# Attention loop rebuilt as a three-deep software pipeline, with the loads and fill work moved to new trips

A Trainium2 kernel in Tile, reviewed for correctness before it was run.

## The reference

~~~python
import math
import jax, jax.numpy as jnp
from jax import lax
import numpy as np
D_MODEL = 1024
BATCH = 1
SEQ = 1024
DEPTH = 2
A_WIDTH = D_MODEL // 4
A_GROUPS = 4
A_KERNEL = 31
B_HEADS = 4
B_HEAD_DIM = D_MODEL // 16
B_WIDTH = B_HEADS * 2 * B_HEAD_DIM
C_WIDTH = D_MODEL // 4
C_HEADS = 4
C_HEAD_DIM = C_WIDTH // C_HEADS
CHUNK = 128
MIX_WIDTH = A_WIDTH + B_WIDTH + C_WIDTH
IN_WIDTH = 2 * A_WIDTH + 3 * B_WIDTH + 2 * C_WIDTH
FFN_DIM = ((8 * D_MODEL // 3 + 127) // 128) * 128
FFN_KERNEL = 3
ROPE_THETA = 10000.0
ATTN_BLOCK = 128
LN_EPS = 1e-5
DEEPNORM_ALPHA = (2 * DEPTH) ** 0.25
DEEPNORM_BETA = (8 * DEPTH) ** -0.25
kernel_name = "hybrid_conv_diffattn_gmlp_deepnorm"
def layer_norm(x, g, b):
    xf = x.astype(jnp.float32)
    mu = jnp.mean(xf, axis=-1, keepdims=True)
    var = jnp.mean(jnp.square(xf - mu), axis=-1, keepdims=True)
    return ((xf - mu) * lax.rsqrt(var + LN_EPS) * g + b).astype(x.dtype)
def group_norm_channels(x, g, b, groups):
    shp = x.shape
    xf = x.astype(jnp.float32).reshape(shp[:-1] + (groups, shp[-1] // groups))
    mu = jnp.mean(xf, axis=-1, keepdims=True)
    var = jnp.mean(jnp.square(xf - mu), axis=-1, keepdims=True)
    y = ((xf - mu) * lax.rsqrt(var + LN_EPS)).reshape(shp)
    return (y * g + b).astype(x.dtype)
def rms_norm(x, g):
    xf = x.astype(jnp.float32)
    y = xf * lax.rsqrt(jnp.mean(jnp.square(xf), axis=-1, keepdims=True) + LN_EPS)
    return (y * g).astype(x.dtype)
def causal_dwconv(x, w, b):
    k = w.shape[0]
    y = lax.conv_general_dilated(
        x, w[:, None, :].astype(x.dtype), window_strides=(1,), padding=[(k - 1, 0)],
        dimension_numbers=("NWC", "WIO", "NWC"), feature_group_count=x.shape[-1])
    return y + b
def rope_tables(positions):
    inv_freq = 1.0 / (ROPE_THETA ** (jnp.arange(0, B_HEAD_DIM, 2, dtype=jnp.float32) / B_HEAD_DIM))
    ang = positions.astype(jnp.float32)[..., None] * inv_freq
    ang = jnp.concatenate([ang, ang], axis=-1)
    return jnp.cos(ang), jnp.sin(ang)
def apply_rope(x, cos, sin):
    half = x.shape[-1] // 2
    rot = jnp.concatenate([-x[..., half:], x[..., :half]], axis=-1)
    return (x.astype(jnp.float32) * cos + rot.astype(jnp.float32) * sin).astype(x.dtype)
def conformer_conv(z, conv_w, conv_b, gn_g, gn_b):
    a, g = jnp.split(z, 2, axis=-1)
    y = a * jax.nn.sigmoid(g)
    y = causal_dwconv(y, conv_w, conv_b)
    y = group_norm_channels(y, gn_g, gn_b, A_GROUPS)
    return jax.nn.silu(y)
def diff_attention(q, k, v, lam_p, subln_g, cos, sin, lam_init):
    bsz, seq = q.shape[0], q.shape[1]
    q = q.reshape(bsz, seq, B_HEADS, 2, B_HEAD_DIM)
    k = k.reshape(bsz, seq, B_HEADS, 2, B_HEAD_DIM)
    v = v.reshape(bsz, seq, B_HEADS, 2 * B_HEAD_DIM)
    cb, sb = cos[:, :, None, None, :], sin[:, :, None, None, :]
    q = apply_rope(q, cb, sb).transpose(0, 2, 3, 1, 4)
    k = apply_rope(k, cb, sb).transpose(0, 2, 3, 1, 4)
    v = v.transpose(0, 2, 1, 3)
    lp = lam_p.astype(jnp.float32)
    lam = jnp.exp(jnp.sum(lp[0] * lp[1])) - jnp.exp(jnp.sum(lp[2] * lp[3])) + lam_init
    scale = B_HEAD_DIM ** -0.5
    outs = []
    for i in range(seq // ATTN_BLOCK):
        q0 = i * ATTN_BLOCK
        end = q0 + ATTN_BLOCK
        qb = q[:, :, :, q0:end]
        kb = k[:, :, :, :end]
        vb = v[:, :, :end]
        s = jnp.einsum("bhmqd,bhmkd->bhmqk", qb, kb).astype(jnp.float32) * scale
        mask = jnp.arange(end)[None, :] <= (q0 + jnp.arange(ATTN_BLOCK))[:, None]
        p = jax.nn.softmax(jnp.where(mask, s, -jnp.inf), axis=-1)
        a = p[:, :, 0] - lam * p[:, :, 1]
        outs.append(jnp.einsum("bhqk,bhke->bhqe", a.astype(vb.dtype), vb))
    o = jnp.concatenate(outs, axis=2)
    o = (rms_norm(o, subln_g) * (1.0 - lam_init)).astype(v.dtype)
    return o.transpose(0, 2, 1, 3).reshape(bsz, seq, B_WIDTH)
def chunked_spatial_gating(z, ln_g, ln_b, w_sp, b_sp):
    bsz, seq = z.shape[0], z.shape[1]
    z = jax.nn.gelu(z, approximate=False)
    u, v = jnp.split(z, 2, axis=-1)
    v = layer_norm(v, ln_g, ln_b)
    v = v.reshape(bsz, seq // CHUNK, CHUNK, C_HEADS, C_HEAD_DIM)
    w = jnp.where(jnp.tril(jnp.ones((CHUNK, CHUNK), dtype=bool)), w_sp, 0)
    sv = jnp.einsum("hts,bnshd->bnthd", w, v) + b_sp.T[None, None, :, :, None]
    return u * sv.reshape(bsz, seq, C_WIDTH)
def conv_ffn(h, w_up, b_up, conv_w, conv_b, w_down, b_down):
    up = causal_dwconv(h @ w_up + b_up, conv_w, conv_b)
    g, val = jnp.split(up, 2, axis=-1)
    return (jax.nn.silu(g) * val) @ w_down + b_down
def setup_inputs(seed: int = 0) -> dict:
    key = jax.random.key(seed)
    ks = jax.random.split(key, 32)
    f32 = jnp.float32
    nrm = lambda k, shp, s: jax.random.normal(k, shp, f32) * s
    L, D, F = DEPTH, D_MODEL, FFN_DIM
    offset = jax.random.randint(ks[2], (BATCH, 1), 0, 1024, dtype=jnp.int32)
    return {
        "x": nrm(ks[0], (BATCH, SEQ, D), 1.0),
        "c": nrm(ks[1], (BATCH, D), 1.0),
        "positions": offset + jnp.arange(SEQ, dtype=jnp.int32)[None, :],
        "w_ada": nrm(ks[3], (L, D, 6 * D), 0.1 * D ** -0.5),
        "b_ada": nrm(ks[4], (L, 6 * D), 0.01),
        "w_in": nrm(ks[5], (L, D, IN_WIDTH), D ** -0.5),
        "b_in": nrm(ks[6], (L, IN_WIDTH), 0.02),
        "conv_a_w": nrm(ks[7], (L, A_KERNEL, A_WIDTH), A_KERNEL ** -0.5),
        "conv_a_b": nrm(ks[8], (L, A_WIDTH), 0.02),
        "gn_a_g": 1.0 + nrm(ks[9], (L, A_WIDTH), 0.02),
        "gn_a_b": nrm(ks[10], (L, A_WIDTH), 0.02),
        "lam_p": nrm(ks[11], (L, 4, B_HEAD_DIM), 0.1),
        "subln_g": 1.0 + nrm(ks[12], (L, 2 * B_HEAD_DIM), 0.02),
        "ln_c_g": 1.0 + nrm(ks[13], (L, C_WIDTH), 0.02),
        "ln_c_b": nrm(ks[14], (L, C_WIDTH), 0.02),
        "w_sp": nrm(ks[15], (L, C_HEADS, CHUNK, CHUNK), 0.5 * CHUNK ** -0.5),
        "b_sp": 1.0 + nrm(ks[16], (L, C_HEADS, CHUNK), 0.02),
        "w_out": nrm(ks[17], (L, MIX_WIDTH, D), DEEPNORM_BETA * MIX_WIDTH ** -0.5),
        "b_out": nrm(ks[18], (L, D), 0.02),
        "w_up": nrm(ks[19], (L, D, 2 * F), D ** -0.5),
        "b_up": nrm(ks[20], (L, 2 * F), 0.02),
        "conv_f_w": nrm(ks[21], (L, FFN_KERNEL, 2 * F), FFN_KERNEL ** -0.5),
        "conv_f_b": nrm(ks[22], (L, 2 * F), 0.02),
        "w_down": nrm(ks[23], (L, F, D), DEEPNORM_BETA * F ** -0.5),
        "b_down": nrm(ks[24], (L, D), 0.02),
        "ln_g": 1.0 + nrm(ks[25], (L, 2, D), 0.02),
        "ln_b": nrm(ks[26], (L, 2, D), 0.02),
    }
def reference(x, c, positions, w_ada, b_ada, w_in, b_in, conv_a_w, conv_a_b, gn_a_g, gn_a_b,
              lam_p, subln_g, ln_c_g, ln_c_b, w_sp, b_sp, w_out, b_out, w_up, b_up,
              conv_f_w, conv_f_b, w_down, b_down, ln_g, ln_b):
    cos, sin = rope_tables(positions)
    c_act = jax.nn.silu(c)
    splits = [2 * A_WIDTH, 2 * A_WIDTH + B_WIDTH, 2 * A_WIDTH + 2 * B_WIDTH,
              2 * A_WIDTH + 3 * B_WIDTH]
    for l in range(DEPTH):
        lam_init = 0.8 - 0.6 * math.exp(-0.3 * l)
        mod = (c_act @ w_ada[l] + b_ada[l])[:, None, :]
        sh1, sc1, g1, sh2, sc2, g2 = jnp.split(mod, 6, axis=-1)
        h = x * (1.0 + sc1) + sh1
        z = h @ w_in[l] + b_in[l]
        z_a, z_q, z_k, z_v, z_c = jnp.split(z, splits, axis=-1)
        y_a = conformer_conv(z_a, conv_a_w[l], conv_a_b[l], gn_a_g[l], gn_a_b[l])
        y_b = diff_attention(z_q, z_k, z_v, lam_p[l], subln_g[l], cos, sin, lam_init)
        y_c = chunked_spatial_gating(z_c, ln_c_g[l], ln_c_b[l], w_sp[l], b_sp[l])
        y = jnp.concatenate([y_a, y_b, y_c], axis=-1) @ w_out[l] + b_out[l]
        x = layer_norm(DEEPNORM_ALPHA * x + (1.0 + g1) * y, ln_g[l, 0], ln_b[l, 0])
        h = x * (1.0 + sc2) + sh2
        y = conv_ffn(h, w_up[l], b_up[l], conv_f_w[l], conv_f_b[l], w_down[l], b_down[l])
        x = layer_norm(DEEPNORM_ALPHA * x + (1.0 + g2) * y, ln_g[l, 1], ln_b[l, 1])
    return x
_first_inputs = setup_inputs
def setup_inputs(seed=0):
    import zlib
    import numpy as np
    out = dict(_first_inputs(seed))
    spreads = {}
    factors = {'conv_a_b': 8.0,
     'gn_a_g': 8.0,
     'gn_a_b': 8.0,
     'subln_g': 8.0,
     'ln_c_g': 8.0,
     'ln_c_b': 8.0,
     'b_sp': 8.0,
     'b_up': 6.148,
     'conv_f_b': 6.543}
    for name, (base, spread) in spreads.items():
        noise = np.random.default_rng([zlib.crc32(name.encode()), seed]).standard_normal(out[name].shape)
        drawn = base * np.exp(spread * noise) if base else spread * noise
        out[name] = __import__('jax').numpy.asarray(drawn.astype(out[name].dtype))
    for name, factor in factors.items():
        out[name] = (out[name] * factor).astype(out[name].dtype)
    return out
_narrow_inputs = setup_inputs
def setup_inputs(seed=0):
    out = dict(_narrow_inputs(seed))
    wider = {'gn_a_g': 4.77,
     'gn_a_b': 4.42,
     'subln_g': 3.54,
     'ln_c_g': 12.0,
     'ln_c_b': 12.0,
     'b_sp': 5.9,
     'b_out': 5.97}
    for name, times in wider.items():
        mean = out[name].mean()
        out[name] = (mean + times * (out[name] - mean)).astype(out[name].dtype)
    return out
_drawn_inputs = setup_inputs
def setup_inputs(seed=0):
    import zlib
    import numpy as np
    out = dict(_drawn_inputs(seed))
    spreads = {}
    factors = {}
    for name, (base, spread) in spreads.items():
        noise = np.random.default_rng([zlib.crc32(name.encode()), seed]).standard_normal(out[name].shape)
        drawn = base * np.exp(spread * noise) if base else spread * noise
        out[name] = __import__('jax').numpy.asarray(drawn.astype(out[name].dtype))
    for name, factor in factors.items():
        out[name] = (out[name] * factor).astype(out[name].dtype)
    return out
~~~

## The kernel before

This version passed the check below.

Parts that the change does not touch are left out, as marked.

~~~python
import math
from collections import deque
from itertools import chain
from contextlib import ExitStack, nullcontext
import numpy as np
import concourse.bass as bass
import concourse.tile as tile
from concourse import mybir
from concourse.masks import make_identity
F32 = mybir.dt.float32
F32R = mybir.dt.float32r
BF16 = mybir.dt.bfloat16
I32 = mybir.dt.int32
AF = mybir.ActivationFunctionType
ALU = mybir.AluOpType
AX = mybir.AxisListType
P = 128
D = 1024
S = 1024
L = 2
KT = D // P
NT = S // P
FF = 2816
NF = FF // P
EPS = 1e-5
ALPHA = (2 * L) ** 0.25
NEG = -1.0e30
KA = (0, 1, 6, 7)
PC = {}
def _pc(name, n, off=[0]):
    PC[name] = off[0]
    off[0] += n
for _n, _w in (("bada", 48), ("bin", 20), ("caw", 62), ("cab", 2), ("gng", 2), ("gnb", 2), ("subg", 1), ("bsp", 4),
               ("bup", 44), ("cfw", 132), ("cfb", 44), ("lng", 16), ("lnb", 16),
               ("bout", 8), ("bdn", 8)):
    _pc(_n, _w)
NPC = PC["bdn"] + 8
ZT = {"a": 0, "g": 2, "q": 4, "k": 8}
class Trunk:
    def __init__(self, ctx, tc, a):
        self.tc, self.nc, self.a = tc, tc.nc, a
        self.bufs = {"Xa": 2, "Xb": 2, "Xc": 4, "Ya": 8, "Yb": 4, "Yc": 4, "Ra": 4, "Rb": 4, "tmp": 4, "raw": 3, "rows": 3}
        self.pages = ctx.enter_context(tc.tile_pool(name="pages", bufs=1))
        self.const = ctx.enter_context(tc.tile_pool(name="const", bufs=1))
        self.small = ctx.enter_context(tc.tile_pool(name="small", bufs=2))
        self.ps_ctx = None
        self.mark = None
        self.dram = ctx.enter_context(tc.tile_pool(name="dram", bufs=1, space=bass.MemoryType.DRAM))
# ... lines 49 to 54 left out
    def page(self, tag, nm, dt=F32, shape=(P, 1024)):
        return self.pages.tile(list(shape), dt, tag=tag, name=self.nm(nm), bufs=self.bufs[tag])
    def psum(self, mm, bank, fill=0):
# ... lines 58 to 60 left out
        self.ps = self.ps_ctx.enter_context(
            self.tc.tile_pool(name=self.nm("ps"), bufs=1, space=bass.MemoryType.PSUM, reuse_waits="tile"))
        self.psb = {"mm": mm, "bank": bank, "fill": fill}
    def mm(self, nm):
        return self.ps.tile([P, 1024], F32, tag="mm", name=self.nm(nm), bufs=self.psb["mm"])
    def bank(self, nm, tag="bank"):
        tag = tag if self.psb[tag] else "bank"
        return self.ps.tile([P, 512], F32, tag=tag, name=self.nm(nm), bufs=self.psb[tag])
    def sm(self, nm, shape, dt=F32, bufs=2):
        return self.small.tile(list(shape), dt, tag=nm, name=self.nm(nm), bufs=bufs)
    def cst(self, nm, shape, dt=F32):
        return self.const.tile(list(shape), dt, tag=nm, name=nm, bufs=1)
    def pump(self, n):
        with self.tc.high_priority(offset=-self.bg_off):
            while n > 0 and self.bg:
                try:
                    self.step(self.bg[0])
# ... lines 78 to 80 left out
    def step(self, gen):
        if self.mark is None:
            next(gen)
        else:
            with self.tc.issue_after(self.mark.ins):
                next(gen)
    def mix(self, a, b):
        live = [a, b]
        while live:
            for g in list(live):
                try:
                    with self.tc.high_priority(offset=-600 if g is b else 0):
                        next(g)
                    yield
                except StopIteration:
                    live.remove(g)
    def drain_bg(self):
        self.pump(1 << 30)
    def split(self, hi, lo, src, lo_eng=None):
        nc = self.nc
        nc.scalar.copy(hi, src)
        (lo_eng or nc.gpsimd).tensor_tensor(out=lo, in0=src, in1=hi.bitcast(F32), op=ALU.subtract)
    def mm3(self, ps, lh, ll, rh, rl, first, last):
        mm = self.nc.tensor.matmul
        mm(ps, lh, rh, start=first, stop=False)
        mm(ps, lh, rl, start=False, stop=False)
# ... lines 107 to 126 left out
    def setup(self):
        nc, a = self.nc, self.a
        self.ident = self.cst("ident", [P, P])
        make_identity(nc, self.ident)
        self.identb = self.cst("identb", [P, P], BF16)
        nc.vector.tensor_copy(self.identb, self.ident)
        self.maskb = self.cst("maskb", [P, P], BF16)
        nc.gpsimd.memset(self.maskb, 0.0)
# ... lines 135 to 142 left out
        nc.sync.dma_start(craw, a["c_t"])
        nc.scalar.activation(out=self.cact, in_=craw, func=AF.Silu)
        self.pc = []
        for l in range(L):
            t = self.cst(f"pc{l}", [P, NPC])
            nc.sync.dma_start(t, a["pcol"][l])
            self.pc.append(t)
        self.rope_c = self.cst("rope_c", [P, 2])
        nc.sync.dma_start(self.rope_c, a["rope_c"])
        self.lam_cols()
        d = lambda nm, sh, dt=F32: self.dram.tile(list(sh), dt, name=nm, tag=nm, bufs=1)
# ... lines 154 to 156 left out
        self.d_v = [d(f"d_v{l}", [4, P, NT, P]) for l in range(L)]
        self.d_yb = [d(f"d_yb{l}", [2, P, S]) for l in range(L)]
        self.d_xb = d("d_xb", [NT, P, D])
        self.d_act = [d(f"d_act{l}", [NF, P, S]) for l in range(L)]
        self.d_r = [d(f"d_r{l}", [NT, P, D]) for l in range(L)]
        self.d_gab = d("d_gab", [L, 2, 2 * KT, P])
    def lam_cols(self):
# ... lines 164 to 171 left out
        nc.vector.tensor_reduce(out=e, in_=pr, axis=AX.X, op=ALU.add)
        nc.scalar.activation(out=e, in_=e, func=AF.Exp)
        for l in range(L):
            init = 0.8 - 0.6 * math.exp(-0.3 * l)
            nl = self.cst(f"nlam{l}", [P, 1])
            nc.vector.tensor_tensor(out=nl, in0=e[:, l, 1:2], in1=e[:, l, 0:1], op=ALU.subtract)
            nc.vector.tensor_scalar(out=nl, in0=nl, scalar1=-init, scalar2=None, op0=ALU.add)
            self.nlam.append(nl)
            sg = self.cst(f"subs{l}", [P, 1])
            nc.vector.tensor_scalar(out=sg, in0=self.col(l, "subg"), scalar1=1.0 - init, scalar2=None, op0=ALU.mult)
            self.subs.append(sg)
    def rope_tables(self):
        nc, a = self.nc, self.a
# ... lines 185 to 188 left out
        nc.vector.tensor_scalar(out=ang, in0=ang, scalar1=self.rope_c[:, 0:1], scalar2=None, op0=ALU.mult)
        yield
        n = self.page("Rb", "turns")
        big = 1.5 * 2.0 ** 23
        nc.vector.tensor_scalar(out=n, in0=ang, scalar1=1.0 / (2 * math.pi), scalar2=big, op0=ALU.mult, op1=ALU.add)
        nc.vector.tensor_scalar(out=n, in0=n, scalar1=-big, scalar2=None, op0=ALU.add)
        yield
        rest = 2 * math.pi
        for i in range(4):
# ... lines 198 to 203 left out
            nc.vector.scalar_tensor_tensor(out=ang, in0=n, scalar=-cpart, in1=ang, op0=ALU.mult, op1=ALU.add)
            yield
        lim = 3.1415925
        nc.vector.tensor_scalar(out=ang, in0=ang, scalar1=-lim, scalar2=lim, op0=ALU.max, op1=ALU.min)
        nc.scalar.activation(out=n, in_=ang, func=AF.Sin, scale=self.rope_c[:, 1:2])
        nc.sync.dma_start(self.d_trig[1], n)
        yield
        nc.vector.scalar_tensor_tensor(out=ang, in0=ang, scalar=-1.0, in1=ang, op0=ALU.mult, op1=ALU.min)
        nc.vector.tensor_scalar(out=ang, in0=ang, scalar1=0.5 * math.pi, scalar2=None, op0=ALU.add)
        co = self.page("Rb", "cosw")
        nc.scalar.activation(out=co, in_=ang, func=AF.Sin)
        nc.sync.dma_start(self.d_trig[0], co)
        yield
# ... lines 217 to 287 left out
    def to_h(self, rows, H, half, sc, sh, w):
# ... lines 289 to 291 left out
        for k in range(KT):
# ... lines 293 to 295 left out
            self.evac_h(pb, H, k, sl, sc, sh, "dp" if w == 0 and k % 2 else "ad")
    def evac_h(self, pb, H, k, sl, sc, sh, mode):
        nc = self.nc
        hi, lo = H
# ... lines 300 to 331 left out
    def proj(self, l, m, H, tag, lo_eng=None):
        return self.proj_mm(self.load_win(l, m, tag, lo_eng), H)
    def rotate(self, rot, ps, bias, scale):
        for b in range(4):
            src = slice((b ^ 1) * 32, (b ^ 1) * 32 + 32)
            self.nc.scalar.activation(out=rot[b * 32:b * 32 + 32], in_=ps[src], func=AF.Identity, bias=bias[src],
                                      scale=scale)
    def proj_fill(self, l, m, H, tag, z, bias, scale, rot):
        hi, lo = self.load_win(l, m, tag)
        for half in range(2):
# ... lines 342 to 366 left out
    def group_norm(self, l, acc, O):
# ... lines 368 to 401 left out
        for c in range(2):
# ... lines 403 to 410 left out
            self.ya.append(ya)
    def proj_tm(self, l, j, H, O, evac):
        nc = self.nc
        wh, wl = [], []
# ... lines 415 to 435 left out
    def stage_v(self, l, H, O):
        nc = self.nc
        brow = self.bias_row(l, 0, 512)
        def evac(tp, ps):
            vf = self.page("Ra", "vf", shape=(P, 2, 4, P))
            nc.vector.tensor_tensor(out=vf.rearrange("p t h e -> p t (h e)"), in0=ps.rearrange("p (t e) -> p t e", t=2),
# ... lines 442 to 489 left out
    def stage_c(self, l, H, O):
# ... lines 491 to 495 left out
        uv, vhl = [], [(self.page("Rb", "cvh", F32R, (P, 4, 256)), self.page("Rb", "cvl", F32R, (P, 4, 256))) for _
                       in range(2)]
        def evac(tp, ps):
            zc = self.page("tmp", "zc", shape=(P, 2, 512))
            nc.vector.tensor_tensor(out=zc, in0=ps.rearrange("p (t e) -> p t e", t=2),
                                    in1=brow.unsqueeze(1).to_broadcast([P, 2, 512]), op=ALU.add)
            g = self.page("Ra", "uv", shape=(P, 2, 512))
            nc.scalar.activation(out=g, in_=zc, func=AF.Gelu)
            uv.append(g)
            mv = self.sm("cmv", [P, 2, 2])
            st = self.sm("cst", [P, 2, 6])
# ... lines 507 to 519 left out
            n = slice((tp % 2) * 2, (tp % 2) * 2 + 2)
            self.split(vh[:, n], vl[:, n], v, nc.vector)
            self.pump(14)
        self.proj_tm(l, 1, H, O, evac)
        return whl, uv, vhl
    def stage_c_tail(self, l, O, whl, uv, vhl):
        nc = self.nc
        yc = [self.page(O + "a", "yc", shape=(P, 4, 256)) for _ in range(2)]
        for h in range(4):
            pb = self.bank("sv")
            hs = slice(h * 64, (h + 1) * 64)
            for q in range(2):
# ... lines 532 to 540 left out
        for c in range(2):
            hi, lo = self.page(O + "a", "ych", F32R), self.page(O + "a", "ycl", F32R)
            for q in range(2):
                pb = self.bank("yct")
                qs = slice(q * 512, (q + 1) * 512)
                for j in range(4):
                    nc.tensor.transpose(pb[:, j * P:(j + 1) * P], yc[q][:, j, c * P:(c + 1) * P], self.ident)
                nc.scalar.copy(hi[:, qs], pb)
                nc.vector.tensor_tensor(out=lo[:, qs], in0=pb, in1=hi[:, qs].bitcast(F32), op=ALU.subtract)
            self.yc.append((hi, lo))
    def glu_gate(self, l, c, psg):
        sig = self.page("tmp", "sig")
        halves = psg if isinstance(psg, list) else [psg]
        n = S // len(halves)
        for i, p in enumerate(halves):
            self.nc.scalar.activation(out=sig[:, i * n:(i + 1) * n], in_=p, func=AF.Sigmoid,
                                      bias=self.col(l, "bin", ZT["g"] + c))
        return sig
    def glu(self, l, c, sig, psa, O):
        y = self.page(O + "c", "convy")
        self.nc.vector.scalar_tensor_tensor(out=y, in0=psa, scalar=self.col(l, "bin", ZT["a"] + c), in1=sig,
                                            op0=ALU.add, op1=ALU.mult)
        self.y.append(y)
        self.acc.append(self.page(O + "c", "convacc"))
    def za_first(self, l, O):
        return [self.load_win(l, ZT[z], O + "b", self.nc.vector) for z in "ga"]
    def stage1(self, l, H, O, pre):
# ... lines 568 to 574 left out
        if l == 0:
            self.mod_cfg = ("Rb", "Rb")
            self.bg.append(self.mix(self.mods(0, (2,)), self.conv_taps(l, self.y[0], self.acc[0], 0)))
        else:
            self.bg.append(self.conv_taps(l, self.y[0], self.acc[0], 0))
        self.stage_v(l, H, O)
        self.glu(l, 1, sig, self.proj(l, ZT["a"] + 1, H, O + "b", nc.vector), O)
        self.bg.append(self.conv_taps(l, self.y[1], self.acc[1], 1))
        cst = self.stage_c(l, H, O)
        self.qk_head(l, 0, H, O, 15)
        self.stage_c_tail(l, O, *cst)
        self.drain_bg()
        gn = self.group_norm(l, self.acc, O)
        grow = self.gate_row(l, 0)
        self.woA = []
        for h in range(1, 3):
            for w in range(2):
                if h == 1:
                    self.woA.append(self.scaled_wout(l, KA[len(self.woA)], grow, self.page(O + "a", "wout")))
                self.qk_head(l, h, H, O, 0, (w,))
                for _ in range(5):
                    next(gn, None)
            if h == 1:
                stk = self.load_stacks(l, 0)
        for _ in gn:
            pass
        self.lhs_a(O)
        vp = self.load_vp(l, 0)
        self.lhsB, self.lhs0, self.wB = [], [], []
        self.qk_head(l, 3, H, O, 0, (0,))
        wk = self.load_win(l, ZT["k"] + 3, O + "b")
        self.wA = []
        with self.tc.manual_schedule(engines={nc.tensor.engine, nc.scalar.engine, nc.vector.engine}):
            r = self.attention(l, H, self.X, O, stk, vp, grow, wk)
        self.psum(3, 2)
        self.up_first(l, O + "c")
        return r, self.lhsB, self.wB[2:]
    def lhs_a(self, O):
        self.lhsA = []
        for c in range(2):
            hi, lo = self.page(O + "a", "yah", F32R), self.page(O + "a", "yal", F32R)
            self.split(hi, lo, self.ya[c])
            self.lhsA.append((hi, lo))
        self.lhsA += self.yc
    def scaled_wout(self, l, k, grow, raw):
        self.nc.sync.dma_start(raw, self.a["w_out"][l, k * P:(k + 1) * P, :])
        self.nc.gpsimd.tensor_tensor(out=raw, in0=raw, in1=grow, op=ALU.mult)
        return raw
    def load_wout(self, l, k, O, grow, raw):
        return self.split_wout(O, self.scaled_wout(l, k, grow, raw))
    def split_wout(self, O, raw):
        nc = self.nc
        hi, lo = self.page(O + "b", "woh", F32R), self.page(O + "c", "wol", F32R)
        self.split(hi, lo, raw)
        return hi, lo
    def gab(self, l, g, i):
        return self.d_gab[l, g, i * KT:(i + 1) * KT].rearrange("k p -> (k p)").partition_broadcast(P)
    def gate_row(self, l, g):
        row = self.page("rows", "grow")
        self.nc.sync.dma_start(row, self.gab(l, g, 0))
        return row
    def load_stacks(self, l, h, X=None):
        nc = self.nc
        if X is None:
            stk = []
            for tag, d in (("Ra", self.d_q), ("Rb", self.d_k)):
                for x in range(2):
                    t = self.page(tag, "stk", F32R)
                    nc.sync.dma_start(t.bitcast(F32), d[l][h, :, x, :])
                    stk.append(t)
            return stk
        q = self.page(X + "b", "stq", F32R, (P, 2, 1024))
# ... lines 647 to 650 left out
    def load_vp(self, l, h):
        v = self.page("raw", "vp", shape=(P, NT, P))
        self.nc.sync.dma_start(v, self.d_v[l][h])
        return v
    def score(self, ps, stk, i):
# ... lines 656 to 659 left out
        for c0 in range(0, w, 512):
            c1 = min(w, c0 + 512)
            for n, (q, k) in enumerate(((qh, kh), (ql, kh), (qh, kl))):
                for m in range(2):
                    ms = slice(m * 64, m * 64 + 64)
                    nc.tensor.matmul(ps[m][:, c0:c1], q[ms, isl], k[ms, c0:c1], start=n == 0, stop=n == 2 and c1 != w)
        for m in range(2):
            nc.tensor.matmul(ps[m][:, i * P:w], self.identb, self.maskb, start=False, stop=True)
    def att_max(self, u):
        nc = self.nc
        w, ps = u["w"], u["ps"]
        mx = u["mx"] = self.sm("mx", [P, 2], bufs=4)
        if u["small"]:
            nc.vector.tensor_reduce(out=mx, in_=u["ps2"].rearrange("p (m k) -> p m k", m=2)[:, :, :w], axis=AX.X,
                                    op=ALU.max, negate=True)
        else:
            for m in range(2):
                nc.vector.tensor_reduce(out=mx[:, m:m + 1], in_=ps[m][:, :w], axis=AX.X, op=ALU.max, negate=True)
    def att_score(self, u, stk):
        u["w"] = (u["i"] + 1) * P
        u["small"] = u["i"] < 4
        if u["small"]:
            ps2 = u["ps2"] = self.mm("sc")
            u["ps"] = [ps2[:, 0:512], ps2[:, 512:1024]]
        else:
            u["ps"] = [self.mm("sc"), self.mm("sc")]
        self.score(u["ps"], stk, u["i"])
    def att_exp(self, u):
        nc = self.nc
        w = u["w"]
        if u["small"]:
            p2 = self.page("tmp", "p")
            pr = u["p"] = [p2[:, 0:512], p2[:, 512:1024]]
        else:
            pr = u["p"] = [self.page("tmp", "p") for _ in range(2)]
        sums = u["sums"] = self.sm("sums", [P, 2], bufs=4)
        for m in range(2):
            nc.scalar.activation(out=pr[m][:, :w], in_=u["ps"][m][:, :w], func=AF.Exp, bias=u["mx"][:, m:m + 1],
                                 accum_out=sums[:, m:m + 1])
    def att_diff(self, l, u):
        nc = self.nc
        w, sums = u["w"], u["sums"]
        rc = u["rc"] = self.sm("rc", [P, 2], bufs=4)
        nc.vector.reciprocal(out=rc, in_=sums)
        rho = self.sm("rho", [P, 1], bufs=4)
        nc.vector.tensor_scalar(out=rho, in0=rc[:, 1:2], scalar1=sums[:, 0:1], scalar2=self.nlam[l], op0=ALU.mult,
                                op1=ALU.mult)
        ad = u["p"][0]
        nc.vector.scalar_tensor_tensor(out=ad[:, :w], in0=u["p"][1][:, :w], scalar=rho, in1=ad[:, :w], op0=ALU.mult,
                                       op1=ALU.add)
    def att_turn(self, u, at):
        nc = self.nc
        i, ad = u["i"], u["p"][0]
        a = u["a"] = self.page(at, "at")
        for b0 in range(0, i + 1, 4):
            b1 = min(i + 1, b0 + 4)
            pb = self.bank("at")
            for j in range(b0, b1):
                nc.tensor.transpose(pb[:, (j - b0) * P:(j - b0 + 1) * P], ad[:, j * P:(j + 1) * P], self.ident)
            nc.scalar.copy(a[:, b0 * P:b1 * P], pb[:, :(b1 - b0) * P])
    def att_out(self, u):
        nc = self.nc
        i, vp, a = u["i"], u["vp"], u["a"]
        po = self.bank("pv")
        for j in range(i + 1):
            nc.tensor.matmul(po[:, 0:P], a[:, j * P:(j + 1) * P], vp[:, j, :], start=j == 0, stop=j == i)
        o = u["ot"][:, i, :]
        nc.scalar.activation(out=o, in_=po[:, 0:P], func=AF.Identity, scale=u["rc"][:, 0:1])
        nc.scalar.activation(out=po[:, 256:384], in_=o, func=AF.Square, accum_out=u["ss"][:, i:i + 1])
    def head_norm(self, ot, ss, halves):
        nc = self.nc
        cs = slice(halves[0] * 4, halves[-1] * 4 + 4)
        nc.vector.tensor_scalar(out=ss[:, cs], in0=ss[:, cs], scalar1=1.0 / P, scalar2=None, op0=ALU.mult)
        self.rsqrt(ss[:, cs], ss[:, cs])
    def head_scale(self, ot, ss, halves):
        cs = slice(halves[0] * 4, halves[-1] * 4 + 4)
        o = ot[:, cs]
        self.nc.vector.tensor_tensor(out=o, in0=o, in1=ss[:, cs].unsqueeze(2).to_broadcast([P, 4 * len(halves), P]),
                                     op=ALU.mult)
    def head_turn(self, l, h, O, ot, halves):
        nc = self.nc
        if h < 2:
            yb = self.page("tmp", "yb")
        elif len(self.lhsB) < h - 1:
            self.lhsB.append((self.page(O + "a", "ybh", F32R), self.page(O + "a", "ybL", F32R)))
        if h >= 2:
            hi, lo = self.lhsB[h - 2]
        for half in halves:
            hs = slice(half * 512, (half + 1) * 512)
            pb = self.bank("obt")
            for i in range(4):
                nc.tensor.transpose(pb[:, i * P:(i + 1) * P], ot[:, half * 4 + i, :], self.ident)
            nc.scalar.activation(out=(yb if h < 2 else hi)[:, hs], in_=pb, func=AF.Identity, scale=self.subs[l])
            if h >= 2:
                nc.vector.scalar_tensor_tensor(out=lo[:, hs], in0=pb, scalar=self.subs[l], in1=hi[:, hs].bitcast(F32),
                                               op0=ALU.mult, op1=ALU.subtract)
        if h < 2:
            nc.sync.dma_start(self.d_yb[l][h], yb)
    def load_yb(self, l, h, O):
        raw = self.page(O + "a", "ybr")
        self.nc.sync.dma_start(raw, self.d_yb[l][h])
        hi, lo = self.page(O + "a", "ybh", F32R), self.page(O + "a", "ybL", F32R)
        self.split(hi, lo, raw)
        return hi, lo
    def key_chunks(self, l, h, H, w):
        nc = self.nc
        m = ZT["k"] + h
        hi, lo = w
        bias = self.col(l, "bin", m)
        z, rot = self.page("raw", "z"), self.page("Rb", "rot")
        for half in range(2):
            sl = slice(half * 512, (half + 1) * 512)
            pb = self.bank("prf", "fill")
            for k in range(KT):
                ks = slice(k * P, (k + 1) * P)
                self.mm3(pb, hi[:, ks], lo[:, ks], H[0][k][:, sl], H[1][k][:, sl], k == 0, k == KT - 1)
                if k == 3:
                    yield
            nc.scalar.activation(out=z[:, sl], in_=pb, func=AF.Identity, bias=bias)
            self.rotate(rot[:, sl], pb, bias, 1.0)
            yield
        nc.vector.tensor_tensor(out=z, in0=z, in1=self.trig[0], op=ALU.mult)
        nc.vector.tensor_tensor(out=rot, in0=rot, in1=self.trig[1], op=ALU.mult)
        yield
        nc.vector.tensor_tensor(out=z, in0=z, in1=rot, op=ALU.add)
        nc.scalar.copy(rot.bitcast(F32R), z)
        nc.vector.tensor_tensor(out=z, in0=z, in1=rot, op=ALU.subtract)
        for x, t in enumerate((rot, z)):
            nc.sync.dma_start(self.d_k[l][h, :, x, :], t)
        yield
    def fill_chunks(self, lhs, w, r, tiles, scale=1.0):
        for t in tiles:
            yield from self.out_fill_steps(lhs, w, r, t, scale)
    def attention(self, l, H, X, O, stk, vp, grow, wk):
        nc = self.nc
        r = {}
        order = (4, 5, 0, 1, 2, 3, 6, 7)
        keys = self.key_chunks(l, 3, H, wk)
        fillA = self.fill_chunks(self.lhsA, self.wA, r, order, 1.0 if l else ALPHA)
        fill0 = self.fill_chunks(self.lhs0, self.wB, r, order)
        raws = ab = pend = None
        late = iter(())
        def finish(u):
            self.att_diff(l, u)
        units = [(h, n, i) for h in range(4)
                 for n, i in enumerate((7, 6, 3, 5, 2, 4, 1, 0) if h < 3 else (7, 6, 5, 4, 0, 1, 2, 3))]
        prev = None
        heads = {}
        for g, (h, n, i) in enumerate(units):
            if n == 0:
                heads[h] = (self.page("rows" if h else "raw", "ot", shape=(P, NT, P)), self.sm("oss", [P, NT]))
                if h:
                    stk, vp = nxt, nvp
            ot, ss = heads[h]
            u = {"i": i, "vp": vp, "ot": ot, "ss": ss}
            self.att_score(u, stk)
            if prev:
                self.att_diff(l, prev)
            self.att_max(u)
            if prev:
                self.att_turn(prev, (O if g < 6 else X) + "c")
            self.att_exp(u)
            fills = keys if g < 6 else fillA if g < 20 else fill0
            if not 6 <= g < 8 and not 20 <= g < 24:
                next(fills, None)
            if prev:
                self.att_out(prev)
            if g in (8, 10, 12, 14) or g >= 24:
                next(fills, None)
            if h and n == 1:
                self.head_norm(*heads[h - 1], (0, 1))
            if h and n == 2:
                self.head_scale(*heads[h - 1], (0, 1))
                self.head_turn(l, h - 1, O, heads[h - 1][0], (0, 1))
            if h == 3 and n == 5:
                self.head_norm(ot, ss, (1,))
            if h == 3 and n == 6:
                self.head_scale(ot, ss, (1,))
                self.head_turn(l, h, O, ot, (1,))
            if g == 4:
                if l == 0:
                    ab = self.page("rows", "ab")
                    nc.sync.dma_start(ab, self.gab(0, 0, 1))
                raws = self.page(X + "a", "wout", shape=(P, 4, 1024))
                for k in range(len(self.woA), 4):
                    self.woA.append(self.scaled_wout(l, KA[k], grow, raws[:, k - 2]))
            if 4 <= g < 8:
                self.wA.append(self.split_wout(O, self.woA[g - 4]))
            if h == 0:
                t = order[n]
                r[t] = self.load_res(t, ab) if n >= 5 else None
                if n == 5:
                    for t in order[:5]:
                        r[t] = self.load_res(t, ab)
            if h == 1 and n == 0 and l == 0:
                self.mod_cfg = (None, None)
                mt = self.page(X + "a", "wada", shape=(P, 4, 1024))
                self.mod_tile = [mt[:, j] for j in range(4)]
                late = self.mods(0, (3, 4))
            if n == (1 if h else 6) and h + 1 < 4:
                nxt = self.load_stacks(l, h + 1, X)
                nvp = self.load_vp(l, h + 1)
            if g in (20, 21):
                self.lhs0.append(self.load_yb(l, g - 20, O))
            if 20 <= g < 24:
                self.wB.append(self.load_wout(l, g - 18, O, grow, self.page(O + "a", "wout")))
            next(late, None)
            prev = u
        self.att_diff(l, prev)
        self.att_turn(prev, X + "c")
        next(fill0, None)
        self.att_out(prev)
        self.head_norm(ot, ss, (0,))
        for _ in fillA:
            pass
        for _ in fill0:
            pass
        self.head_scale(ot, ss, (0,))
        self.head_turn(l, 3, O, ot, (0,))
        if l == 0:
            for _ in late:
                pass
            self.affine_cols(0, 1)
        return r
    def out_fill_steps(self, lhs, w, r, t, scale):
        nc = self.nc
        ts_ = slice(t * P, (t + 1) * P)
        lhs = lhs[:4]
        for n in range(2):
            ns = slice(n * 512, (n + 1) * 512)
            pb = self.bank("of", "fill")
            for k in range(len(lhs)):
                self.mm3(pb, lhs[k][0][:, ts_], lhs[k][1][:, ts_], w[k][0][:, ns], w[k][1][:, ns], k == 0,
                         k == len(lhs) - 1)
            nc.vector.scalar_tensor_tensor(out=r[t][:, ns], in0=r[t][:, ns], scalar=scale, in1=pb, op0=ALU.mult,
                                           op1=ALU.add)
            yield
    def load_res(self, t, ab):
        x = self.page("Ra" if t < 4 else "Rb", "r")
        if ab is None:
            self.nc.sync.dma_start(x, self.d_xb[t])
        else:
            self.nc.sync.dma_start(x, self.a["x"][0, t * P:(t + 1) * P, :])
            self.nc.gpsimd.tensor_tensor(out=x, in0=x, in1=ab, op=ALU.add)
        return x
    def out_group(self, lhs, w, r, after=None, tiles=range(NT), new=False):
        nc = self.nc
        for t in tiles:
            ts_ = slice(t * P, (t + 1) * P)
            ps = self.mm("og")
            for n in range(2):
                ns = slice(n * 512, (n + 1) * 512)
                for k in range(len(lhs)):
                    self.mm3(ps[:, ns], lhs[k][0][:, ts_], lhs[k][1][:, ts_], w[k][0][:, ns], w[k][1][:, ns], k == 0,
                             k == len(lhs) - 1)
            if new:
                nc.scalar.copy(r[t], ps)
            else:
                nc.vector.tensor_tensor(out=r[t], in0=ps, in1=r[t], op=ALU.add)
            if after:
                after(t)
    def boundary(self, l, w, lhs, wts, r, X):
        nc = self.nc
        H = self.alloc_h(X) if w else self.alloc_comb(X, "Y" if X == "X" else "X")
        nl, nw = (l, 1) if w == 0 else (l + 1, 0)
        sc, sh = self.modc[nl, nw, "sc"], self.modc[nl, nw, "sh"]
        def after(t):
            self.ln_rows(r[t], w == 0 and t >= 4)
            if w == 0:
                nc.sync.dma_start(self.d_r[l][t], r[t])
            if t % 4 == 3:
                if w:
                    self.to_h(r, H, t // 4, sc, sh, w)
                else:
                    (self.comb_late if t < 4 else self.comb_early)(r, H, sc, sh)
        self.out_group(lhs, wts, r, after, (4, 5, 6, 7, 0, 1, 2, 3) if w == 0 else range(NT))
        return H
    def parts(self, tag, n, dt=F32R):
        out = []
        for _ in range(4 // n):
            t = self.page(tag, "comb", dt, (P, n, 512))
            out += [t[:, i] for i in range(n)]
        return out
    def alloc_comb(self, X, Y):
        H = {}
# ... lines 945 to 955 left out
    def comb_in(self, r, half, q, sc, sh, out):
        pb = self.bank("tr")
        for j in range(4):
            self.nc.tensor.transpose(pb[:, j * P:(j + 1) * P], r[half * 4 + j][:, q * P:(q + 1) * P], self.ident)
        self.nc.scalar.activation(out=out, in_=pb, func=AF.Identity, scale=sc[:, q:q + 1], bias=sh[:, q:q + 1])
    def comb_split(self, o, k, src, eng):
        self.nc.scalar.copy(o[0][k], src)
        eng.tensor_tensor(out=o[1][k], in0=src, in1=o[0][k].bitcast(F32), op=ALU.subtract)
    def comb_early(self, r, H, sc, sh):
# ... lines 965 to 999 left out
    def residual(self, l, r, tag):
        nc = self.nc
        ag, ab = self.page(tag, "ag"), self.page(tag, "ab")
        nc.sync.dma_start(ag, self.a["ln_g"][l, 1].partition_broadcast(P))
        nc.vector.tensor_scalar(out=ag, in0=ag, scalar1=ALPHA, scalar2=None, op0=ALU.mult)
        nc.sync.dma_start(ab, self.gab(l + 1, 0, 1))
        for t in range(NT):
            nc.vector.tensor_tensor(out=r[t], in0=r[t], in1=ag, op=ALU.mult)
            nc.vector.tensor_tensor(out=r[t], in0=r[t], in1=ab, op=ALU.add)
            nc.sync.dma_start(self.d_xb[t], r[t])
            yield
    def residual_in(self, l, r, X):
        nc = self.nc
# ... lines 1013 to 1017 left out
        for t in range(NT):
# ... lines 1019 to 1022 left out
            nc.vector.tensor_tensor(out=r[t], in0=r[t], in1=xt, op=ALU.add)
            yield
    def ffn_cols(self, l):
        nc = self.nc
# ... lines 1027 to 1044 left out
    def usplit(self, n, src, tag=None):
        if tag:
            self.up_w[n] = self.page(tag, "uw", F32R, (P, 2, 512))
        w = self.up_w[n]
        self.split(w[:, 0], w[:, 1], src, self.nc.vector)
    def up_first(self, l, c):
        nc = self.nc
# ... lines 1052 to 1067 left out
    def product(self, ps, H, n, more=False):
        w = self.up_w[n]
        hi, lo = H[{1: "B11", 2: "B21", 3: "B22", 4: "T4", 5: "T1", 6: "T2", 7: "T3"}[n]]
        mm = self.nc.tensor.matmul
        for k in range(4):
            ks = slice(k * P, (k + 1) * P)
            mm(ps, w[:, 0, ks], hi[k], start=k == 0 and not more, stop=False, skip_group_check=True)
            mm(ps, w[:, 0, ks], lo[k], start=False, stop=False, skip_group_check=True)
            mm(ps, w[:, 1, ks], hi[k], start=False, stop=k == 3, skip_group_check=True)
    def up_phase(self, l, H, A):
# ... lines 1078 to 1085 left out
        ugs, uv = [self.page("tmp", "cv") for _ in range(2)], self.page("tmp", "cv")
        raws = [self.page("raw", "wu") for _ in range(3)] + [self.page("tmp", "wu")]
        mods = iter(())
        if l == 0:
# ... lines 1090 to 1096 left out
        def cast(n, src):
            act.copy(self.up_w[n][:, 0], src)
        def sub(n, src):
            tt(self.up_w[n][:, 1], src, self.up_w[n][:, 0].bitcast(F32), ALU.subtract)
        def lin(m, c, u):
            act.activation(out=u, in_=c, func=AF.Identity, bias=self.ffcc[:, m:m + 1], scale=self.ffw[:, 2, m:m + 1])
        def taps(m, c, u):
            for d in (1, 2):
                v.scalar_tensor_tensor(out=u[:, d:], in0=c[:, :S - d], scalar=self.ffw[:, 2 - d, m:m + 1],
                                       in1=u[:, d:], op0=ALU.mult, op1=ALU.add)
            tt(u[:, 0:2], u[:, 0:2], self.ffcorr[:, m, :])
        b, d = self.bank("upb"), self.bank("upd")
        self.product(d, H, 3)
        self.product(b, H, 1)
# ... lines 1111 to 1204 left out
    def load_act(self, l, f, hi, lo):
# ... lines 1206 to 1208 left out
        return hi, lo
    def load_wdown(self, l, f, hi, lo, grow):
        nc = self.nc
        raw = self.page("raw", "wdn")
# ... lines 1213 to 1325 left out
    def run(self):
# ... lines 1327 to 1332 left out
        X, Y = "X", "Y"
        H = self.alloc_h(X)
# ... lines 1335 to 1346 left out
_INS = ("x", "positions", "c_t", "pcol", "prow", "rope_c", "w_ada", "w_fm", "w_tm", "lam_p", "w_sp", "w_out",
# ... lines 1348 to 1380 left out
def kernel(**inputs):
# ... lines 1382 to 1385 left out
    for name, v in _layout(inputs).items():
        arrays[f"in_{name}"] = v
        aps[name] = nc.dram_tensor(f"in_{name}", v.shape, mybir.dt.from_np(v.dtype), kind="ExternalInput").ap()
    aps["out"] = nc.dram_tensor("out_dram", (1, S, D), F32, kind="ExternalOutput").ap()
# ... lines 1390 to 1394 left out
~~~

## The change

The attention loop should keep TensorE fed by running each query block over three trips instead of two. Scores, max and exp run in the first trip, difference, transposes and their copies in the second, and the product with V and its evacuation in the third. Fill generators now yield their evacuation as a callable, so the loop can place it after the more urgent ACT and DVE work. Residual loads, weight splits, head norms and the deferred projections move to trips where their pages and operands are available.

~~~diff
--- before.py
+++ after.py
@@ -1,6 +1,7 @@
 import math
 from collections import deque
+from functools import partial
 from itertools import chain
 from contextlib import ExitStack, nullcontext
 import numpy as np
 import concourse.bass as bass
@@ -706,24 +707,29 @@
                                 op1=ALU.mult)
         ad = u["p"][0]
         nc.vector.scalar_tensor_tensor(out=ad[:, :w], in0=u["p"][1][:, :w], scalar=rho, in1=ad[:, :w], op0=ALU.mult,
                                        op1=ALU.add)
-    def att_turn(self, u, at):
-        nc = self.nc
+    def att_turn(self, u):
         i, ad = u["i"], u["p"][0]
-        a = u["a"] = self.page(at, "at")
+        u["pb"] = []
         for b0 in range(0, i + 1, 4):
             b1 = min(i + 1, b0 + 4)
             pb = self.bank("at")
             for j in range(b0, b1):
-                nc.tensor.transpose(pb[:, (j - b0) * P:(j - b0 + 1) * P], ad[:, j * P:(j + 1) * P], self.ident)
-            nc.scalar.copy(a[:, b0 * P:b1 * P], pb[:, :(b1 - b0) * P])
+                self.nc.tensor.transpose(pb[:, (j - b0) * P:(j - b0 + 1) * P], ad[:, j * P:(j + 1) * P], self.ident)
+            u["pb"].append((b0, b1, pb))
+    def att_copy(self, u, at):
+        a = u["a"] = self.page(at, "at")
+        for b0, b1, pb in u["pb"]:
+            self.nc.scalar.copy(a[:, b0 * P:b1 * P], pb[:, :(b1 - b0) * P])
+    def att_mix(self, u):
+        i, vp, a = u["i"], u["vp"], u["a"]
+        po = u["po"] = self.bank("pv")
+        for j in range(i + 1):
+            self.nc.tensor.matmul(po[:, 0:P], a[:, j * P:(j + 1) * P], vp[:, j, :], start=j == 0, stop=j == i)
     def att_out(self, u):
         nc = self.nc
-        i, vp, a = u["i"], u["vp"], u["a"]
-        po = self.bank("pv")
-        for j in range(i + 1):
-            nc.tensor.matmul(po[:, 0:P], a[:, j * P:(j + 1) * P], vp[:, j, :], start=j == 0, stop=j == i)
+        i, po = u["i"], u["po"]
         o = u["ot"][:, i, :]
         nc.scalar.activation(out=o, in_=po[:, 0:P], func=AF.Identity, scale=u["rc"][:, 0:1])
         nc.scalar.activation(out=po[:, 256:384], in_=o, func=AF.Square, accum_out=u["ss"][:, i:i + 1])
     def head_norm(self, ot, ss, halves):
@@ -774,12 +780,14 @@
                 ks = slice(k * P, (k + 1) * P)
                 self.mm3(pb, hi[:, ks], lo[:, ks], H[0][k][:, sl], H[1][k][:, sl], k == 0, k == KT - 1)
                 if k == 3:
                     yield
-            nc.scalar.activation(out=z[:, sl], in_=pb, func=AF.Identity, bias=bias)
-            self.rotate(rot[:, sl], pb, bias, 1.0)
-            yield
+            def evac(sl=sl, pb=pb):
+                nc.scalar.activation(out=z[:, sl], in_=pb, func=AF.Identity, bias=bias)
+                self.rotate(rot[:, sl], pb, bias, 1.0)
+            yield evac
         nc.vector.tensor_tensor(out=z, in0=z, in1=self.trig[0], op=ALU.mult)
+        yield
         nc.vector.tensor_tensor(out=rot, in0=rot, in1=self.trig[1], op=ALU.mult)
         yield
         nc.vector.tensor_tensor(out=z, in0=z, in1=rot, op=ALU.add)
         nc.scalar.copy(rot.bitcast(F32R), z)
@@ -796,15 +804,14 @@
         order = (4, 5, 0, 1, 2, 3, 6, 7)
         keys = self.key_chunks(l, 3, H, wk)
         fillA = self.fill_chunks(self.lhsA, self.wA, r, order, 1.0 if l else ALPHA)
         fill0 = self.fill_chunks(self.lhs0, self.wB, r, order)
-        raws = ab = pend = None
+        raws = ab = None
         late = iter(())
-        def finish(u):
-            self.att_diff(l, u)
         units = [(h, n, i) for h in range(4)
-                 for n, i in enumerate((7, 6, 3, 5, 2, 4, 1, 0) if h < 3 else (7, 6, 5, 4, 0, 1, 2, 3))]
-        prev = None
+                 for n, i in enumerate(((3, 7, 6, 2, 5, 1, 4, 0), (7, 6, 3, 5, 2, 4, 1, 0), (7, 6, 3, 5, 2, 4, 1, 0),
+                                        (7, 6, 5, 4, 0, 1, 2, 3))[h])]
+        one = two = ev = ev2 = None
         heads = {}
         for g, (h, n, i) in enumerate(units):
             if n == 0:
                 heads[h] = (self.page("rows" if h else "raw", "ot", shape=(P, NT, P)), self.sm("oss", [P, NT]))
@@ -812,69 +819,94 @@
                     stk, vp = nxt, nvp
             ot, ss = heads[h]
             u = {"i": i, "vp": vp, "ot": ot, "ss": ss}
             self.att_score(u, stk)
-            if prev:
-                self.att_diff(l, prev)
+            if one:
+                self.att_diff(l, one)
             self.att_max(u)
-            if prev:
-                self.att_turn(prev, (O if g < 6 else X) + "c")
+            if one:
+                self.att_turn(one)
             self.att_exp(u)
-            fills = keys if g < 6 else fillA if g < 20 else fill0
-            if not 6 <= g < 8 and not 20 <= g < 24:
-                next(fills, None)
-            if prev:
-                self.att_out(prev)
-            if g in (8, 10, 12, 14) or g >= 24:
-                next(fills, None)
-            if h and n == 1:
+            if one:
+                self.att_copy(one, (O if g < 7 else X) + "c")
+            if ev:
+                ev()
+            if two:
+                self.att_mix(two)
+            fills = keys if g < 8 else fillA if g < 22 else fill0
+            ev = next(fills, None) if g < 4 or 10 <= g < 21 or g >= 26 else None
+            if two:
+                self.att_out(two)
+            if 4 <= g < 7:
+                next(keys, None)
+            if h and n == 2:
                 self.head_norm(*heads[h - 1], (0, 1))
-            if h and n == 2:
+            if h and n == 3:
                 self.head_scale(*heads[h - 1], (0, 1))
+            if h and n == 4:
                 self.head_turn(l, h - 1, O, heads[h - 1][0], (0, 1))
-            if h == 3 and n == 5:
+            if h == 3 and n == 6:
                 self.head_norm(ot, ss, (1,))
-            if h == 3 and n == 6:
+            if h == 3 and n == 7:
                 self.head_scale(ot, ss, (1,))
-                self.head_turn(l, h, O, ot, (1,))
+            if 10 <= g < 15 or g >= 26:
+                if ev:
+                    ev()
+                ev = next(fills, None)
             if g == 4:
                 if l == 0:
                     ab = self.page("rows", "ab")
                     nc.sync.dma_start(ab, self.gab(0, 0, 1))
                 raws = self.page(X + "a", "wout", shape=(P, 4, 1024))
                 for k in range(len(self.woA), 4):
                     self.woA.append(self.scaled_wout(l, KA[k], grow, raws[:, k - 2]))
-            if 4 <= g < 8:
-                self.wA.append(self.split_wout(O, self.woA[g - 4]))
-            if h == 0:
-                t = order[n]
-                r[t] = self.load_res(t, ab) if n >= 5 else None
-                if n == 5:
-                    for t in order[:5]:
-                        r[t] = self.load_res(t, ab)
+            k = {4: 0, 5: 1, 8: 2, 9: 3}.get(g)
+            if k is not None:
+                self.wA.append(self.split_wout(O, self.woA[k]))
+            if 7 <= g < 15:
+                r[order[g - 7]] = self.load_res(order[g - 7], ab)
             if h == 1 and n == 0 and l == 0:
                 self.mod_cfg = (None, None)
                 mt = self.page(X + "a", "wada", shape=(P, 4, 1024))
                 self.mod_tile = [mt[:, j] for j in range(4)]
                 late = self.mods(0, (3, 4))
             if n == (1 if h else 6) and h + 1 < 4:
                 nxt = self.load_stacks(l, h + 1, X)
                 nvp = self.load_vp(l, h + 1)
-            if g in (20, 21):
-                self.lhs0.append(self.load_yb(l, g - 20, O))
-            if 20 <= g < 24:
-                self.wB.append(self.load_wout(l, g - 18, O, grow, self.page(O + "a", "wout")))
+            if g == 21:
+                ybr = []
+                for k in range(2):
+                    raw = self.page(O + "a", "ybr")
+                    nc.sync.dma_start(raw, self.d_yb[l][k])
+                    ybr.append(raw)
+                wr = [self.scaled_wout(l, 2 + k, grow, self.page(O + "a", "wout")) for k in range(2)]
+            if g in (23, 24):
+                hi, lo = self.page(O + "a", "ybh", F32R), self.page(O + "a", "ybL", F32R)
+                self.split(hi, lo, ybr[g - 23])
+                self.lhs0.append((hi, lo))
+                self.wB.append(self.split_wout(O, wr[g - 23]))
+            if g == 25:
+                wr = [self.scaled_wout(l, 4 + k, grow, self.page(O + "a", "wout")) for k in range(2)]
+            if g in (28, 29):
+                self.wB.append(self.split_wout(O, wr[g - 28]))
             next(late, None)
-            prev = u
-        self.att_diff(l, prev)
-        self.att_turn(prev, X + "c")
-        next(fill0, None)
-        self.att_out(prev)
+            one, two = u, one
+        self.att_diff(l, one)
+        self.att_turn(one)
+        self.att_copy(one, X + "c")
+        if ev:
+            ev()
+        self.att_mix(two)
+        ev = next(fill0, None)
+        self.att_out(two)
+        self.head_turn(l, 3, O, ot, (1,))
+        self.att_mix(one)
+        self.att_out(one)
         self.head_norm(ot, ss, (0,))
-        for _ in fillA:
-            pass
-        for _ in fill0:
-            pass
+        if ev:
+            ev()
+        for ev in fill0:
+            ev()
         self.head_scale(ot, ss, (0,))
         self.head_turn(l, 3, O, ot, (0,))
         if l == 0:
             for _ in late:
@@ -890,11 +922,10 @@
             pb = self.bank("of", "fill")
             for k in range(len(lhs)):
                 self.mm3(pb, lhs[k][0][:, ts_], lhs[k][1][:, ts_], w[k][0][:, ns], w[k][1][:, ns], k == 0,
                          k == len(lhs) - 1)
-            nc.vector.scalar_tensor_tensor(out=r[t][:, ns], in0=r[t][:, ns], scalar=scale, in1=pb, op0=ALU.mult,
-                                           op1=ALU.add)
-            yield
+            yield partial(nc.vector.scalar_tensor_tensor, out=r[t][:, ns], in0=r[t][:, ns], scalar=scale, in1=pb,
+                          op0=ALU.mult, op1=ALU.add)
     def load_res(self, t, ab):
         x = self.page("Ra" if t < 4 else "Rb", "r")
         if ab is None:
             self.nc.sync.dma_start(x, self.d_xb[t])
~~~

## The check

The check is the build for the chip, then a run in the instruction-level simulator with its race detector on. The run must end, and the outputs must be finite and agree with the reference within bounds. The ways it can end:

A. it passes
B. a data race: two accesses to the same memory (SBUF, PSUM or DRAM) that nothing orders, a PSUM bank conflict among them
C. a semaphore race: a wait that different increments can meet, or an increment or clear that is not ordered with a wait and can change what the wait sees
D. deadlock or hang: instructions wait on each other for ever, whether the build finds the cycle, the simulator stops, or the run times out
E. NaN or inf turns up in an output or on the way
F. wrong values: finite, but they differ from the reference by more than the check allows
G. a read of memory that was never written or still holds another tile's data, or an access out of bounds
H. the build refuses the kernel: no space, an operand or instruction that the hardware rules do not allow, or a check of the builder such as low-precision accumulation
I. the chip stops the program with an error

## The review, before the run

TensorE, ScalarE and VectorE run in written order inside `manual_schedule`. The main risk is therefore a slot whose release stands later in one of those orders. Trips are numbered g = 0..31.

**Deferred evacuations.** `keys` has seven steps.
- Steps 1–4 run at g = 0..3. Evac 0 is returned at g=1 and called at g=2. Evac 1 is returned at g=3 and called at g=4, before `ev` becomes None.
- Steps 5–7 come from `next(keys, None)` at g=4..6. They yield nothing callable, so discarding the result loses nothing.
- `fillA` gets 11 steps at g=10..20 plus 5 extra at g=10..14, which is 16 = 8 tiles × 2. The last callable runs at g=21.
- `fill0` gets 12 steps at g=26..31, one in the tail and three in `for ev in fill0`, again 16.
- Each callable runs before the next fill matmuls, so even one fill bank suffices.

**PSUM "bank".** `att_turn` now issues up to two banks of transposes before either copy.
- If the second bank must wait, it waits on the first `att_copy`. That copy follows `att_exp(u)` on ACT.
- The exp needs only earlier scores and maxima, plus `tmp` pages. At worst these are one old `p[0]`, two new pages and a `yb`, which is 4 of 4.
- `po` is written by `att_mix` and freed by `att_out` in the same trip. No cycle was found.

**O+"c", 4 slots.** An `at` page now lives from trip k+1 to k+2.
- At g=5, `at3`, `at4` and `wol0` are live. `wol1` enters after `att_mix` has released `at3`.
- At g=6, `at4`, `at5`, `wol0` and `wol1` make exactly four.
- `wol2` and `wol3` move to g=8 and 9, after `at5` is released at g=7. Unit 6 onward uses X+"c", whose H contents were last read at g=3.
- A leftover conv output here, possible since `group_norm` is not fully shown, would be tight but is released by `lhs_a`.

**rows, 3 slots.** If the trig tables sit here, the first is released at g=4 before `ab` is written.
- `ab` now lasts until the load at g=14.
- `ot1` is first written at g=10, giving `grow`, `ab`, `ot1`. `ot2` comes at g=18, after `ab` is done. `ot3` comes at g=26, after `ot1` is turned at g=20.

**raw, 3 slots.** `vp0`, `z` and `ot0` fill it. `z` is still written before `ot0` at g=2. `vp1` at g=6 takes `z`'s slot. `vp0`'s last matmul is at g=9, before `vp2` is requested.

**O+"a", 8 slots.** `lhsA` is last read at g=20.
- Two `ybr` and two `wout` pages arrive at g=21, then four split pages, at most 8.
- At g=28 there are four `lhs0` pages, two `wout` and two `lhsB`, again 8.
- The final `lhsB` pair uses pages freed by the splits at g=28 and 29.

**Residual tiles.** Loads at g=7..14 follow `order`. Each precedes its first fill: tile 4 is loaded at g=7 and used at g=10, tile 7 at g=14 and g=19. Head 0's stacks leave Ra and Rb after the scores at g=7.

**Indices and statistics.** All three completed heads finish `att_out` at n=1 of the next head. Norm, scale and turn follow at n=2, 3 and 4. For head 3, blocks 7..4 are out by n=5 and normalised at n=6; blocks 0..3 are complete before the tail norm. `rc` needs two generations and has four buffers; `oss` never needs a third.

**DRAM.** `d_yb` is written at g=12 and 20 and read at g=21. The last K projection is stored at g=6 and loaded at g=17. Tile tracks both.

**Numerics.** The formulas, dtypes, accumulation flags and scales are unchanged. `partial` keeps the right `r[t]`, `pb` and `ns`, and `evac` binds `sl` and `pb` by default arguments.

The least trusted place is page residency around g=4..9. `raws` now survives until g=9 while `mt` is requested at g=8. Two X+"a" slots hold both, provided the unshown lines of `load_stacks` do not also use that tag.

Chances: A 0.80, B 0.02, C 0.01, D 0.09, E 0.01, F 0.03, G 0.02, H 0.02, I 0.00.

Forecast: A

## The result

The version deadlocked.

~~~text
DeadlockException: Deadlock detected!
Tile ffcc_1856_13183 (needed by I-13188, InstTensorTensor from kernel.py::1065) is waiting for a slot of tag 'ffcc' of pool 'small' (bufs=1); all of that tag's slots are held by ffcc_821_4556.
Tile ffcorr_1857_13184 (needed by I-13187, InstTensorTensor from kernel.py::1064) is waiting for a slot of tag 'ffcorr' of pool 'small' (bufs=1); all of that tag's slots are held by ffcorr_822_4557.
Tile stq_523_3232 (needed by I-3233, InstDMACopy from kernel.py::648) is waiting for a slot of tag 'Xb' of pool 'pages' (bufs=2); all of that tag's slots are held by stq_366_2512, stq_412_2662.
Tile wada_396_2606 (needed by I-2607, InstDMACopy from kernel.py::224) is waiting for a slot of tag 'Xa' of pool 'pages' (bufs=2); all of that tag's slots are held by stk_367_2514, wout_340_2413.
Tile vp_414_2666 (needed by I-2667, InstDMACopy from kernel.py::654) is waiting for a slot of tag 'raw' of pool 'pages' (bufs=3); all of that tag's slots are held by ot_286_2158, vp_276_2079, vp_368_2516.
If the tiles on a line above must be live at the same time, raise bufs= for their tag or give some of them another tag.
  line 1421, in kernel: with tile.TileContext(nc, schedule_with_timeline_sim=True) as tc:
~~~

## The repair

A later version passed the same check. Against the failing version:

~~~diff
--- before.py
+++ after.py
@@ -858,22 +858,21 @@
                     nc.sync.dma_start(ab, self.gab(0, 0, 1))
                 raws = self.page(X + "a", "wout", shape=(P, 4, 1024))
                 for k in range(len(self.woA), 4):
                     self.woA.append(self.scaled_wout(l, KA[k], grow, raws[:, k - 2]))
             k = {4: 0, 5: 1, 8: 2, 9: 3}.get(g)
             if k is not None:
                 self.wA.append(self.split_wout(O, self.woA[k]))
             if 7 <= g < 15:
                 r[order[g - 7]] = self.load_res(order[g - 7], ab)
-            if h == 1 and n == 0 and l == 0:
+            if h == 1 and n == 3 and l == 0:
                 self.mod_cfg = (None, None)
-                mt = self.page(X + "a", "wada", shape=(P, 4, 1024))
-                self.mod_tile = [mt[:, j] for j in range(4)]
+                self.mod_tile = [self.page(X + "c", "wada") for _ in range(2)]
                 late = self.mods(0, (3, 4))
             if n == (1 if h else 6) and h + 1 < 4:
                 nxt = self.load_stacks(l, h + 1, X)
                 nvp = self.load_vp(l, h + 1)
             if g == 21:
                 ybr = []
                 for k in range(2):
                     raw = self.page(O + "a", "ybr")
                     nc.sync.dma_start(raw, self.d_yb[l][k])
~~~

## Why

The cycle is over the two slots of tag `Xa` and runs through the written order of the engines in `manual_schedule`. Trips are g = 8h + n.

The `Xa` tiles in code order, with `"Xa": 2`:
- At g=4, `raws = self.page(X + "a", "wout", shape=(P, 4, 1024))`. The `wout` tiles taken under O lie in `Ya`, so `wout_340` is `raws`. `woA` already has two entries, so k=2 and k=3 use `raws[:, 0]` and `raws[:, 1]` of this one page.
- At g=6 (h=0, n=6), `load_stacks(l, 1, X)` and `load_vp`. The consecutive numbers `stq_366`, `stk_367` and `vp_368` fit this call, so the key stack takes an `Xa` slot. Head 1 scores with it through g=15.
- At g=8 (h=1, n=0), `mt = self.page(X + "a", "wada", shape=(P, 4, 1024))`, then `next(late, None)` at the end of the trip. This is `wada_396`.

The change replaced splits at g=4..7 with `k = {4: 0, 5: 1, 8: 2, 9: 3}.get(g)`. The last read of `raws`, the split of `woA[3]`, moved from g=7 to g=9. Before, it stood ahead of the request for `mt`. Now it stands behind it.

So both holders come before the waiter in code, and both of their last reads come after it: g=9 for `raws`, g=15 for `stk_367`. `wada_396` waits for either page. The split's copy runs on ScalarE, which keeps written order, behind the exp of g=9, and that exp needs the maximum that stands on VectorE behind the step of `late` at g=8. Once an in-order engine stops at work that needs `wada`, the g=9 split cannot run, and no `Xa` slot is freed.

A second line of the message places the stop. `vp_276`, head 0's V, is still held. Its last reader is `att_mix(two)` at g=9, for the unit of g=7, and this stands before the g=9 split. The program therefore stopped between the request at g=8 and that matmul.

The other lines fit as consequences:
- `vp_414` is requested at g=9 and waits on `vp_276`, `ot_286` and `vp_368`, whose last uses are at g=9 or later.
- `stq_523` belongs to g=17 and waits for a head 1 or head 2 stack.
- The `ffcc` and `ffcorr` waits belong to a later FFN phase.

The repair cures the cycle. `self.page(X + "c", "wada")` takes the tile out of `Xa`, which from g=4 of the printed loop then serves `raws` and the key stacks. Head 2's stack is requested at g=9 after the split of `woA[3]` and can take the slot of `raws`. Two `wada` pages and the two `at` pages that are live together make exactly the four slots of `Xc`.

Moving the request to `n == 3` (g=11) alone would probably not do (not run). Head 2's stack would take the slot of `raws` first, and `stk_367` stays until g=15, behind the g=11 request. Whether the new tag alone at n=0 would pass is not run either. Using two pages instead of four slices fits `wada` into `Xc`; it is not by itself what breaks the cycle.

The deferred evacuations, `att_mix` and `att_copy`, the residual loads and the head norms are unchanged by the repair, and none of them requests or holds an `Xa` slot.

The message names the instruction of `mods` that was parked, the DMA I-2607 into `wada_396`; of the three engines it is VectorE that stops at work on that page. That closes the cycle.

## On a chip

The build refuses the kernel, so nothing reached a chip. A program that kept these waits would be expected to hang rather than compute wrongly, because they could never be met; the Trainium skill's "Debugging Trainium Hangs" lists an unsatisfiable set of dependencies as a kernel-level cause. No run on a chip is shown.

## The review in hindsight

The review went to the right place and still forecast A. Its step was: "`raws` now survives until g=9 while `mt` is requested at g=8. Two X+"a" slots hold both, provided the unshown lines of `load_stacks` do not also use that tag." The overlap was found correctly, but the count rested on that condition. D received 0.09.

Printed code made the condition doubtful. `q = self.page(X + "b", "stq", F32R, (P, 2, 1024))` takes one page of `Xb` per head, and `"Xb": 2` is just enough for the current head and the prefetched one. The keys need as much room again, so with them in `Xb` too the prefetch would have no slot until the current head was done. `Xc` has four slots, used in the printed loop for (P, 1024) pages, and receives the `at` pages from g=7, so `Xa` was the likely home. Three tiles for two slots follow from that.

The diff gave a second sign. The old splits ended at g=7, one trip before `mt` was requested, and the new table ends at g=9, one trip after. That reversal of last read and request inside in-order engines deserved more than a tight-fit remark.

The holders of `raw` in the message agree with the review's count, and nothing in the message or the repair contradicts its counts for the fill generators and the `at` lifetimes.

## What to carry to other kernels

When a change delays the last read of a pooled tile, list every tile of that tag in code order with its first write and last read, and check whether each request stands after the release it needs. In engines held to written order, when all of a tag's slots are held, a request placed before the last reads of all current holders is a deadlock as soon as work in between needs the new tile and those last reads must wait behind that work. Count prefetched tiles too, since a stack loaded two trips ahead holds a slot as surely as the one in use. If the count depends on which tag an operand has, look the tag up before calling the fit safe; the slot budget of the other tags shows where it is likely to be, but does not settle it.
